# A change to a kernel

A Trainium2 kernel in raw Bass. Each change is traced through the code before it is run; then its result is given, and at the end why.

## The inputs

From the reference program:

~~~python
D_MODEL = 1024
BATCH = 1
SEQ = 256
DEPTH = 4
GRID_W = 64
CTX_LEN = 256
N_MIXERS = 3
Q_BLOCK = 128
ROPE_THETA = 10000.0
EPS = 1e-6
NEG_INF = -1e30
CONV_WIDTH = 3
N_MOD = 6
A_HEADS = 8
A_KV_HEADS = 2
A_HEAD_DIM = D_MODEL // A_HEADS
FILTER_BANDS = 16
FILTER_EMB_DIM = 1 + 2 * FILTER_BANDS
FILTER_WIDTH = 64
FILTER_SIN_FREQ = 1.0
DECAY_TARGET = 1e-2
DECAY_FAST_PCT = 0.3
DECAY_SLOW_PCT = 1.5
C_HEADS = 16
C_KV_HEADS = 2
C_HEAD_DIM = D_MODEL // C_HEADS
WINDOW = 128
D_FF = 2816
N_A = (DEPTH + 2) // 3
N_B = (DEPTH + 1) // 3
N_C = DEPTH // 3
kernel_name = "hybrid_interleaved_dit_ctx_prefix"
_drawn_inputs = setup_inputs
def setup_inputs(seed: int = 0) -> dict:
    key = jax.random.key(seed)
    ks = iter(jax.random.split(key, 40))
    def nrm(shape, scale=1.0):
        return jax.random.normal(next(ks), shape, jnp.float32) * scale
    d = D_MODEL
    a_cols = (A_HEADS + 2 * A_KV_HEADS) * A_HEAD_DIM
    c_cols = (C_HEADS + 2 * C_KV_HEADS) * C_HEAD_DIM
    return {
        'x': nrm((BATCH, SEQ, d)),
        'c': nrm((BATCH, d)),
        'ctx': nrm((BATCH, CTX_LEN, d)),
        'c_ctx': nrm((d,)),
        'mod_w': nrm((DEPTH, d, N_MOD * d), d ** -0.5),
        'mod_b': nrm((DEPTH, N_MOD * d), 0.02),
        'norm_g': 1.0 + nrm((DEPTH, 4, d), 0.05),
        'ffn_w_up': nrm((DEPTH, d, 2 * D_FF), d ** -0.5),
        'ffn_conv_w': nrm((DEPTH, CONV_WIDTH, D_FF), CONV_WIDTH ** -0.5),
        'ffn_conv_b': nrm((DEPTH, D_FF), 0.02),
        'ffn_w_down': nrm((DEPTH, D_FF, d), D_FF ** -0.5),
        'a_w_qkv': nrm((N_A, d, a_cols), d ** -0.5),
        'a_q_gain': 1.0 + nrm((N_A, A_HEAD_DIM), 0.05),
        'a_k_gain': 1.0 + nrm((N_A, A_HEAD_DIM), 0.05),
        'a_w_out': nrm((N_A, A_HEADS * A_HEAD_DIM, d), (A_HEADS * A_HEAD_DIM) ** -0.5),
        'b_w_in': nrm((N_B, d, 3 * d), d ** -0.5),
        'b_b_in': nrm((N_B, 3 * d), 0.02),
        'b_conv_w': nrm((N_B, CONV_WIDTH, 3 * d), CONV_WIDTH ** -0.5),
        'b_conv_b': nrm((N_B, 3 * d), 0.02),
        'b_f_w1': nrm((N_B, FILTER_EMB_DIM, FILTER_WIDTH), FILTER_EMB_DIM ** -0.5),
        'b_f_b1': nrm((N_B, FILTER_WIDTH), 0.1),
        'b_f_w2': nrm((N_B, FILTER_WIDTH, FILTER_WIDTH), FILTER_WIDTH ** -0.5),
        'b_f_b2': nrm((N_B, FILTER_WIDTH), 0.1),
        'b_f_w3': nrm((N_B, FILTER_WIDTH, FILTER_WIDTH), FILTER_WIDTH ** -0.5),
        'b_f_b3': nrm((N_B, FILTER_WIDTH), 0.1),
        'b_f_w4': nrm((N_B, FILTER_WIDTH, 2 * d), FILTER_WIDTH ** -0.5),
        'b_skip': nrm((N_B, d)),
        'b_w_out': nrm((N_B, d, d), d ** -0.5),
        'b_b_out': nrm((N_B, d), 0.02),
        'c_w_qkv': nrm((N_C, d, c_cols), d ** -0.5),
        'c_b_qkv': nrm((N_C, c_cols), 0.02),
        'c_sink': nrm((N_C, C_HEADS)),
        'c_w_out': nrm((N_C, C_HEADS * C_HEAD_DIM, d), (C_HEADS * C_HEAD_DIM) ** -0.5),
        'c_b_out': nrm((N_C, d), 0.02),
    }
def setup_inputs(seed=0):
    import zlib
    import numpy as np
    out = dict(_drawn_inputs(seed))
    spreads = {}
    factors = {'ffn_conv_b': 4.547,
     'a_q_gain': 4.871,
     'a_k_gain': 4.345,
     'b_b_in': 3.776,
     'b_conv_b': 4.085,
     'b_b_out': 23.629,
     'c_b_qkv': 4.864,
     'c_sink': 8.0,
     'c_b_out': 4.963}
    for name, (base, spread) in spreads.items():
        noise = np.random.default_rng([zlib.crc32(name.encode()), seed]).standard_normal(out[name].shape)
        drawn = base * np.exp(spread * noise) if base else spread * noise
        out[name] = jnp.asarray(drawn.astype(out[name].dtype))
    for name, factor in factors.items():
        out[name] = (out[name] * factor).astype(out[name].dtype)
    return out
~~~

## The kernel

This version passes the check below. Parts that the changes do not touch are left out, as marked.

~~~python
import math
from contextlib import ExitStack
import numpy as np
import concourse.bass as bass
from concourse import mybir
F32 = mybir.dt.float32
F32R = mybir.dt.float32r
ALU = mybir.AluOpType
ACT = mybir.ActivationFunctionType
AX = mybir.AxisListType
P = 128
D = 1024
KT = D // P
SEQ = 256
CTX = 256
TOK = SEQ + CTX
DEPTH = 4
GRID_W = 64
DFF = 2816
FM = DFF // P
EPS = 1e-6
TW = 256
A_HEADS, A_KV, A_DH = 8, 2, 128
C_HEADS, C_KV, C_DH = 16, 2, 64
# ... lines 25 to 28 left out
KIND = [i % 3 for i in range(DEPTH)]
# ... lines 30 to 38 left out
NPAR = -(-_n // P)
TILES = []
FIRST = {}
# ... lines 42 to 121 left out
def build(nc, a, out):
    es = ExitStack()
    with es:
        def sem(name):
            return es.enter_context(nc.semaphore(name))
        slab_words = 54400
        es.enter_context(nc.sbuf_tensor("slab", [P, slab_words + 8], F32))
# ... lines 129 to 137 left out
        H = place("h", [P, KT, TOK])
# ... lines 139 to 153 left out
        MA = place("mod_acc", [P, 2, 2, TW])
        par = place("par", [P, NPAR * P])
# ... lines 156 to 160 left out
        small = place("small", [P, 2, 5, 4])
        sinkb = place("sink", [P, C_HEADS])
# ... lines 163 to 171 left out
                assert at + n <= M_END, name
                got.append(place(name, shape, at=at))
                at += n
            return got
        OM, R1, R2, TC = region(("o_mixer", [P, KT, TOK], 0), ("rstd_o", [P, TOK], None),
                                ("rstd_h", [P, TOK], None), ("normed", [P, KT, TOK], None))
# ... lines 178 to 185 stand in the diff
            ("decay", [P, 2, D], None), ("f_w4", [P, D], None), ("f_w", [P, 4 * FW], None), ("f_b", [P, 3], None))
        YS, VX, IF = region(("y_spec", [P, 2, 4, 512], 4 * (16 * TOK + 5 * D + 12 * P)),
                            ("x1v_tok", [P, 2, 2, 512], None), ("idft", [P, 4, SEQ], None))
        FA = place("f_act", [P, 2, SEQ], at=SQ_AT)
        FT = place("f_arg", [P, 2, SEQ], at=SQ_AT + 8 * SEQ)
        VC = place("v_conv", [P, 2, TOK], at=MA_AT)
# ... lines 192 to 194 left out
        maskT = RC[:, 2 * TOK + 5 * P:ROPE_COLS].rearrange("p (b k) -> p b k", b=2)
        lo4 = es.enter_context(nc.psum_tensor("lo4", [P, 4, 512], F32))
        stat = es.enter_context(nc.psum_tensor("stat", [P, 512], F32))
        modp = es.enter_context(nc.psum_tensor("modp", [P, 512], F32))
        hi2 = es.enter_context(nc.psum_tensor("hi2", [P, 2, 512], F32))
        bank = [lo4[:, 0, :], lo4[:, 1, :], lo4[:, 2, :], lo4[:, 3, :], stat[:, :], modp[:, :], hi2[:, 0, :], hi2[:, 1, :]]
        raw_in = [sem("raw_in0"), sem("raw_in1")]
        hi_ready, lo_ready, tile_done = sem("hi_ready"), sem("lo_ready"), sem("tile_done")
        mod_in = [sem("mod_in0"), sem("mod_in1")]
        mod_step, mod_reduced, mod_final = sem("mod_step"), sem("mod_reduced"), sem("mod_final")
        rows_in, rows_clear, const_in, x_in, tab_in = (sem("rows_in"), sem("rows_clear"), sem("const_in"),
                                                       sem("x_in"), sem("tab_in"))
        start_in = sem("start_in")
        consts_set, par_turned, par_ready, silu_ready = (sem("consts_set"), sem("par_turned"), sem("par_ready"),
                                                         sem("silu_ready"))
        x_turned, h_loaded = sem("x_turned"), sem("h_loaded")
        sq_ready, stat_step, root_ready, rstd_ready = (sem("sq_ready"), sem("stat_step"), sem("root_ready"),
                                                       sem("rstd_ready"))
        on_dve, on_pool, h_ready = sem("on_dve"), sem("on_pool"), sem("h_ready")
        hn_dve, hn_pool, uf_ready, uh_ready, u_ready = (sem("hn_dve"), sem("hn_pool"), sem("uf_ready"),
                                                        sem("uh_ready"), sem("u_ready"))
        o_ready = sem("o_ready")
        tap0, tap1, conv_done, silu_done = sem("tap0"), sem("tap1"), sem("conv_done"), sem("silu_done")
        mf_ready, mh_ready, ml_ready = sem("mf_ready"), sem("mh_ready"), sem("ml_ready")
        out_turned, out_copied, out_stored = sem("out_turned"), sem("out_copied"), sem("out_stored")
# ... lines 220 to 227 stand in the diff
        f_mm, f_arg, f_sin, f_h, f_spec, f_sev = (sem("f_mm"), sem("f_arg"), sem("f_sin"), sem("f_h"), sem("f_spec"),
                                                  sem("f_sev"))
        c_turned, c_vt_act, c_vt_dve, c_fwd, c_prod, c_y = (sem("c_turned"), sem("c_vt_act"), sem("c_vt_dve"),
                                                            sem("c_fwd"), sem("c_prod"), sem("c_y"))
        c_inv, c_skip, c_gated, c_hi, c_lo = sem("c_inv"), sem("c_skip"), sem("c_gated"), sem("c_hi"), sem("c_lo")
        dve_chain = sem("dve_chain")
        NL = [TOK if i < DEPTH - 1 else SEQ for i in range(DEPTH)]
        def col(name, r, n=1):
            return par[:, ROW0[name] + r:ROW0[name] + r + n]
        ATT = [i for i in range(DEPTH) if KIND[i] != 1]
        EV = {i: 12 if KIND[i] == 0 else 10 for i in ATT}
        HEADS = {i: A_HEADS if KIND[i] == 0 else C_HEADS for i in ATT}
        VCH = {i: 2 if KIND[i] == 0 else 1 for i in ATT}
        def ahead(per, i):
            return sum(per[j] for j in ATT if j < i)
        def turns_ahead(i):
            return 10 * len([j for j in ATT if j < i])
        def norms_ahead(i):
            return 10 * len([j for j in ATT if j < i and KIND[j] == 0])
        PAIRS = []
        for i in range(DEPTH):
            PAIRS += [("in", i, t) for t in range(12 if KIND[i] == 1 else 6)]
            PAIRS += [("out", i, t) for t in range(4)]
            PAIRS += [("up", i, t) for t in range(FM)]
            PAIRS += [("down", i, t) for t in range(4)]
        PAIR0 = {(ph, i): q for q, (ph, i, t) in enumerate(PAIRS) if t == 0}
        def released(q):
            ph, i, t = PAIRS[q]
            if ph == "in" and KIND[i] == 0:
                return q_evac, ahead(EV, i) + 2 * t + 2
            if ph == "in" and KIND[i] == 2:
                return q_evac, ahead(EV, i) + (2 * t + 2 if t < 4 else t + 5)
            if ph == "in":
                return z_evac, 2 * t + 2
            if ph == "out":
                return o_ready, 2 * i * KT + 2 * t + 2
            if ph == "down":
                return o_ready, (2 * i + 1) * KT + 2 * t + 2
            return (conv_done, i * FM + t + 2) if t % 2 == 0 else (mf_ready, i * FM + t + 1)
# ... lines 267 to 278 stand in the diff
        def _(sp):
            sp.wait_ge(rows_clear, 1)
            for name, k in ROWS:
                src = a[name]
                flat = src.rearrange({1: "(r q) -> r q", 2: "a (r q) -> (a r) q",
# ... lines 284 to 312 left out
            sp.dma_start(sinkb[:, :], a["c_sink"].broadcast_to([P, C_HEADS])).then_inc(start_in, 16)
# ... lines 314 to 331 left out
        def _(pe):
            mm = nc.tensor.matmul
            def reduce_mod(k):
                layer, r = divmod(k, 2 * MB)
                if r == 0 and layer > 0:
                    pe.wait_ge(mod_final, layer)
                pe.wait_ge(mod_step, 8 * (k + 1))
                for v in range(2):
                    for cc in range(2):
                        at = v * NMOD * KT + (r // 2) * 2 + cc
                        last = mm(modp[:, at:at + 1], MA[:, k % 2, v, cc * P:(cc + 1) * P], ones[:, 0:1],
                                  start=(r % 2 == 0 and v == 0 and cc == 0), stop=(r % 2 == 1), skip_group_check=True)
                last.then_inc(mod_reduced, 1)
            def tile(n, q, N, hi, lo, first, last, kt0=0, arrive=None, fresh=False):
# ... lines 346 to 352 left out
                for k in range(nr):
                    if arrive:
                        arrive(kt0 + k)
                    for m in range(w // P):
# ... lines 357 to 361 left out
                        ins = mm(o, l3[:, k, c], x, start=False, stop=(last and k == nr - 1))
# ... lines 363 to 365 left out
                ins.then_inc(tile_done, 1)
# ... lines 367 to 369 left out
            def stat_chunk(seq, c, N):
# ... lines 371 to 374 left out
                mm(bank[4][:, 0:N], ones[:, :], SQ[:, s % 2, 0:N], start=(c == 0), stop=(c == KT - 1)).then_inc(stat_step, 1)
            pe.wait_ge(const_in, 16)
            pe.wait_ge(rows_in, 16 * N_ROW_DMAS)
            for t in range(NPAR):
                last = nc.tensor.transpose(bank[6 + t // 4][:, (t % 4) * P:(t % 4 + 1) * P], PR[:, t, :], ident)
            last.then_inc(par_turned, 1)
            pe.wait_ge(x_in, 64)
            for c in range(KT):
                if c >= 4:
                    pe.wait_ge(h_loaded, c - 3)
                for t in range(4):
                    last = nc.tensor.transpose(bank[c % 4][:, t * P:(t + 1) * P], XR[:, t, c * P:(c + 1) * P], ident)
                last.then_inc(x_turned, 1)
# ... lines 388 to 390 left out
            def turn_q(i, r):
                g = turns_ahead(i) + r
                N = NL[i] if r < 8 else TOK
# ... lines 394 to 398 left out
                if KIND[i] == 0:
                    pe.wait_ge(q_evac, ahead(EV, i) + r + 1)
                    mm(bank[4 + r % 2][:, 0:N], ones[:, :], SQ[:, r % 2, 0:N], start=True, stop=True)
                    mm(bank[6 + r % 2][:, 0:N], rope_mat(0), QK[:, r, 0:N], start=True, stop=True).then_inc(q_turned, 1)
                elif r < 8:
                    pe.wait_ge(q_evac, ahead(EV, i) + r + 1)
                    mm(bank[6 + r % 2][:, 0:N], rope_mat(0), QK[:, r, 0:N], start=True, stop=True).then_inc(q_turned, 1)
                else:
                    pe.wait_ge(q_evac, ahead(EV, i) + 9)
                    mm(bank[4 + r % 2], rope_mat(1 + 2 * (r - 8)), QK[:, 8, :], start=True, stop=True)
                    mm(bank[6 + r % 2], rope_mat(2 + 2 * (r - 8)), QK[:, 8, :], start=True, stop=True).then_inc(q_turned, 1)
            def turn_v(i, j):
                pe.wait_ge(q_evac, ahead(EV, i) + EV[i] - VCH[i] + j + 1)
                pe.wait_ge(q_roped, turns_ahead(i) + 9 + j)
                src = QK[:, EV[i] - VCH[i] + j, :]
                for t in range(4):
                    last = nc.tensor.transpose(bank[4 + j][:, t * P:(t + 1) * P], src[:, t * P:(t + 1) * P], ident)
                last.then_inc(v_turned, 1)
            def attention(i):
                G, A = ahead(HEADS, i), KIND[i] == 0
                ctx = NL[i] == TOK
                part = A_HEADS // A_KV if A else C_HEADS // C_KV
                def scores(h):
                    g = G + h
                    if h == 0:
# ... lines 424 to 430 stand in the diff
                        ps = slice(64 * (h % 2), 64 * (h % 2) + 64)
                        q, k = QK[ps, h // 2, :], KD[ps, h // part, :]
# ... lines 433 to 438 stand in the diff
                    last.then_inc(s_ready, 1)
                def turn(h):
                    g = G + h
                    pe.wait_ge(s_norm, g + 1)
                    if h == 0:
                        pe.wait_ge(*released(PAIR0["out", i] - 2))
                        pe.wait_ge(*released(PAIR0["out", i] - 1))
                    else:
                        pe.wait_ge(p_ev_lat, g)
                        if ctx:
                            pe.wait_ge(p_ev_ctx, CTXG(i) + h)
                    for kt in range(4):
                        for b in range(2):
                            last = nc.tensor.transpose(bank[kt // 2][:, (kt % 2) * SEQ + b * P:(kt % 2) * SEQ + (b + 1) * P],
                                                       PB[:, h % 2, b, kt * P:(kt + 1) * P], ident)
                    if ctx:
                        for kt in range(2):
                            for b in range(2):
                                last = nc.tensor.transpose(bank[2][:, kt * CTX + b * P:kt * CTX + (b + 1) * P],
                                                           PB[:, h % 2, 2, b * CTX + kt * P:b * CTX + (kt + 1) * P], ident)
                    last.then_inc(p_turned, 1)
                def pv(h):
                    g = G + h
                    if h > 0:
                        pe.wait_ge(ao_lo, g)
# ... lines 464 to 475 stand in the diff
                for h in range(HEADS[i]):
# ... lines 477 to 483 stand in the diff
                        pe.wait_ge(tab_in, TAB_AT[1])
                        pe.wait_ge(mod_final, 2)
                        mm(bank[6][0:FW, 0:SEQ], FWT[0:FEMB, 0:FW], FA[0:FEMB, 0, :], start=True, stop=True).then_inc(f_mm, 1)
                    else:
                        pe.wait_ge(f_sin, t)
                        w = FW if t == 1 else 2 * FW
                        mm(bank[6][0:w, 0:SEQ], FWT[0:FW, t * FW:t * FW + w], FA[0:FW, t % 2, :], start=True,
                           stop=True).then_inc(f_mm, 1)
                elif t < 7:
# ... lines 493 to 496 left out
                    for d in range(2):
                        ps = slice(FW * d, FW * d + FW)
                        last = mm(bank[6 + d], FA[ps, 1, tt * P:(tt + 1) * P], W4[ps, hf * 512:(hf + 1) * 512],
                                  start=True, stop=True)
                    last.then_inc(f_mm, 1)
                else:
                    pe.wait_ge(f_h, 4)
                    for x in range(2 * (t - 7), 2 * (t - 7) + 2):
# ... lines 505 to 509 left out
                        for kt in range(2):
                            last = mm(bank[6 + x % 2], DF[:, kt, blk * P:(blk + 1) * P], src[:, kt, hf * 512:(hf + 1) * 512],
                                      start=(kt == 0), stop=(kt == 1))
                        last.then_inc(f_spec, 1)
            def long_conv():
                def turn(w):
# ... lines 516 to 522 left out
                    for tt in range(2):
                        for c in range(4):
                            last = nc.tensor.transpose(bank[4 + tt][:, c * P:(c + 1) * P],
                                                       XV[:, 4 * hf + c, st * SEQ + tt * P:st * SEQ + (tt + 1) * P], ident)
                    last.then_inc(c_turned, 1)
                def forward(w):
# ... lines 529 to 534 left out
                    for j in range(4):
                        for tt in range(2):
                            last = mm(bank[j], DF[:, tt, j * P:(j + 1) * P], VX[:, w % 2, tt, :],
                                      start=(tt == 0), stop=(tt == 1))
                    last.then_inc(c_fwd, 1)
                def inverse(w):
# ... lines 541 to 546 left out
                    for c in range(4):
                        for j in range(4):
                            last = mm(bank[6 + c // 2][:, (c % 2) * SEQ:(c % 2 + 1) * SEQ], YS[:, w % 2, j, c * P:(c + 1) * P],
                                      IF[:, j, :], start=(j == 0), stop=(j == 3))
                    last.then_inc(c_inv, 1)
# ... lines 552 to 560 left out
            for i in range(DEPTH):
# ... lines 562 to 573 left out
                else:
# ... lines 575 to 584 left out
                    attention(i)
                    G, per = ahead(HEADS, i), HEADS[i] // KT
                    arrive = lambda k, G=G, per=per: pe.wait_ge(ao_lo, G + per * (k + 1))
                n0, q0 = FIRST["out", i], PAIR0["out", i]
# ... lines 589 to 598 left out
                n0, q0 = FIRST["up", i], PAIR0["up", i]
                for t in range(FM):
# ... lines 601 to 603 left out
                n0, q0 = FIRST["down", i], PAIR0["down", i]
                for t in range(12):
                    pair, third = divmod(t, 3)
                    n = n0 + t
                    tile(n, q0 + pair, N, MH, ML, third == 0, third == 2, kt0=8 * third,
                         arrive=(lambda k, b=i * FM: pe.wait_ge(ml_ready, b + k + 1)) if pair == 0 else None)
                    end_mods(n)
# ... lines 611 to 618 stand in the diff
                t, g = divmod(x, 2)
                for c in range(4):
                    if t == 0:
                        pe.wait_ge(h_ready, (2 * DEPTH - 1) * KT + 4 * g + c + 1)
                    last = nc.tensor.transpose(bank[x][:, c * P:(c + 1) * P], H[:, 4 * g + c, t * P:(t + 1) * P], ident)
                last.then_inc(out_turned, 1)
        @block.scalar
        def _(act):
            f = nc.scalar.activation
            def hi(n):
# ... lines 629 to 634 left out
                f(WH[:, n % 2, 0:words], RAW[:, n % 2, 0:words], ACT.Copy).then_inc(hi_ready, 1)
# ... lines 636 to 640 left out
            def root(seq, dst, N):
                act.wait_ge(stat_step, KT * (seq + 1))
                f(dst[:, 0:N], bank[4][:, 0:N], ACT.Sqrt, scale=1.0 / D, bias=eps[:, :]).then_inc(root_ready, 1)
            def pre_norm(i, w, N):
# ... lines 645 to 652 left out
                for c in range(KT):
                    act.wait_ge(uf_ready, k * KT + c + 1)
                    f(UH[:, c, 0:N], TC[:, c, 0:N], ACT.Copy).then_inc(uh_ready, 1)
            def o_chunks(seq, t, q, dst, N, bias):
                for m in range(2):
# ... lines 658 to 662 left out
                    else:
                        square(seq, c, src, N)
                        f(dst[:, c, 0:N], src, ACT.Copy).then_inc(o_ready, 1)
# ... lines 666 to 669 left out
            for c in range(KT):
                act.wait_ge(x_turned, c + 1)
                f(H[:, c, :], bank[c % 4], ACT.Copy).then_inc(h_loaded, 1)
            hi(0)
            hi(1)
            def attention_in(i):
                n0, q0, A = FIRST["in", i], PAIR0["in", i], KIND[i] == 0
# ... lines 677 to 686 left out
                for t in range(6):
# ... lines 688 to 690 left out
                    if A:
                        for m in range(2):
                            c = 2 * t + m
                            N = NL[i] if c < 8 else TOK
                            src = bank[b0 + m][:, 0:N]
                            if c < 10:
# ... lines 697 to 700 left out
                                f(QK[:, c, 0:N], src, ACT.Copy, scale=gain).then_inc(q_evac, 1)
                            else:
                                f(QK[:, c, :], src, ACT.Copy).then_inc(q_evac, 1)
# ... lines 704 to 709 left out
            def attention(i):
                G, A = ahead(HEADS, i), KIND[i] == 0
                ctx = NL[i] == TOK
                scale = (A_DH if A else C_DH) ** -0.5
                nE = 4 if ctx else 2
                def exps(h):
                    g, sl = G + h, small[:, h % 2, :, :]
# ... lines 717 to 723 stand in the diff
                            dst = PB[:, h % 2, b, :]
                            src, sc = (bank[6 + b], scale) if A else (SM[:, b, :], 1.0)
                        else:
                            dst = PB[:, h % 2, 2, (b - 2) * CTX:(b - 1) * CTX]
                            src, sc = bank[4][:, (b - 2) * CTX:(b - 1) * CTX], scale
                        last = f(dst, src, ACT.Exp, scale=sc, bias=nm, accum_out=acc)
                    if not A:
                        last = f(sl[:, 4, 0:nE], sl[:, 1, 0:nE], ACT.Exp, bias=sinkb[:, h:h + 1])
                    last.then_inc(s_exp, 1)
# ... lines 733 to 741 stand in the diff
                    if A:
                        f(UH[:, h, 0:N], bank[3][:, 0:N], ACT.Copy).then_inc(ao_hi, 1)
                    else:
                        ps = slice(64 * (h % 2), 64 * (h % 2) + 64)
# ... lines 746 to 755 stand in the diff
                    act.wait_ge(tile_done, n0 + t + 1)
                    hi(n0 + t + 2)
                    for m in range(2):
                        c = 2 * t + m
                        if t < 4:
                            cm, dst = c, X0[:, c, :]
# ... lines 762 to 769 left out
                        f(dst, CV[:, m, :], ACT.Identity, scale=col("b_conv_w", 3 * KT + cm),
# ... lines 771 to 775 left out
                    elif t >= 7:
                        for x in range(2 * (t - 7), 2 * (t - 7) + 2):
                            j, hf = divmod(x, 2)
                            act.wait_ge(f_spec, x + 1)
                            f(BF[:, j, hf * 512:(hf + 1) * 512], bank[6 + x % 2], ACT.Copy).then_inc(f_sev, 1)
            def long_conv():
                def vt(w):
# ... lines 783 to 785 left out
                    f(VX[:, w % 2, 0, :], bank[4], ACT.Copy).then_inc(c_vt_act, 1)
                def part(w):
                    hf, st = divmod(w, 2)
                    for c in range(4):
                        act.wait_ge(c_gated, 4 * w + c + 1)
                        f(UH[:, 4 * hf + c, st * SEQ:(st + 1) * SEQ], XV[:, 4 * hf + c, st * SEQ:(st + 1) * SEQ],
                          ACT.Copy).then_inc(c_hi, 1)
# ... lines 793 to 800 left out
            for i in range(DEPTH):
# ... lines 802 to 817 left out
                for s in range(FM // 2):
# ... lines 819 to 821 left out
                    for m in range(2):
                        c = 2 * s + m
                        if c >= 2:
                            act.wait_ge(ml_ready, i * FM + c - 1)
                        f(CV[:, m, 0:N], bank[2 * ((q0 + 2 * s) % 2) + m][:, 0:N], ACT.Identity,
                          scale=col("ffn_conv_w", (3 * i + 1) * FM + c), bias=col("ffn_conv_b", i * FM + c)).then_inc(tap0, 1)
                    for m in range(2):
                        c = 2 * s + m
                        act.wait_ge(conv_done, i * FM + c + 1)
# ... lines 831 to 850 left out
        def _(dve):
            tt, ts, stt = nc.vector.tensor_tensor, nc.vector.tensor_scalar, nc.vector.scalar_tensor_tensor
            chained = [0]
            def link(ins):
                chained[0] += 1
                ins.then_inc(dve_chain, 1)
                dve.wait_ge(dve_chain, chained[0])
# ... lines 858 to 877 left out
            def finish_mod(i):
                dve.wait_ge(mod_reduced, 2 * MB * (i + 1))
                W = NMOD * KT
                for v in range(2):
                    ins = tt(modv[:, v, :], modp[:, v * W:(v + 1) * W], col("mod_b", i * W, W), ALU.add)
                link(ins)
                for v in range(2):
# ... lines 885 to 889 left out
                    ins = tt(coef[:, v, 3, :], m[5], g[3], ALU.mult)
# ... lines 891 to 896 left out
            def residual(i, w, O, N):
# ... lines 898 to 902 left out
                for c in range(KT):
# ... lines 904 to 909 left out
                    for v in range(N // SEQ):
                        s = slice(v * SEQ, (v + 1) * SEQ)
                        ins = stt(H[:, c, s], TC[:, c, s], coef[:, v, 1 + 2 * w, c:c + 1], H[:, c, s], ALU.mult, ALU.add)
                    ins.then_inc(h_ready, 1)
            def pre_norm(i, w, N):
                k, seq = 2 * i + w, 4 * i + 2 * w
                rstd(seq, R2, N)
                def normed(c):
                    tt(TC[:, c, 0:N], H[:, c, 0:N], R2[:, 0:N], ALU.mult).then_inc(hn_dve, 1)
# ... lines 919 to 922 left out
                for c in range(KT):
# ... lines 924 to 929 left out
                    for v in range(N // SEQ):
                        s = slice(v * SEQ, (v + 1) * SEQ)
                        ins = ts(TC[:, c, s], TC[:, c, s], coef[:, v, 2 * w, c:c + 1],
                                 modv[:, v, 3 * w * KT + c:3 * w * KT + c + 1], ALU.mult, ALU.add)
                    ins.then_inc(uf_ready, 1)
# ... lines 935 to 941 left out
            nc.vector.tensor_copy(par[:, 512:NPAR * P], bank[7][:, 0:NPAR * P - 512]).then_inc(par_ready, 2)
# ... lines 943 to 949 left out
            def rope(i, t):
                for r in (2 * t, 2 * t + 1):
# ... lines 952 to 960 left out
                    if KIND[i] == 0:
                        dve.wait_ge(q_cos, QCOS(i) + r + 1)
                        link(tt(tmp, tmp, QK[:, r, 0:N], ALU.add))
                        tt(QK[:, r, 0:N], tmp, CV[:, r % 2, 0:N], ALU.mult).then_inc(q_roped, 1)
                    elif r < 8:
                        dve.wait_ge(q_cos, QCOS(i) + r + 1)
                        tt(QK[:, r, 0:N], tmp, QK[:, r, 0:N], ALU.add).then_inc(q_roped, 1)
                    else:
                        link(tt(KD[:, r - 8, :], bank[4 + r % 2], cosT, ALU.mult))
                        tt(KD[:, r - 8, :], KD[:, r - 8, :], tmp, ALU.add).then_inc(q_roped, 1)
            def attention_in(i):
                n0 = FIRST["in", i]
# ... lines 973 to 978 left out
                for j in range(VCH[i]):
                    dve.wait_ge(v_turned, ahead(VCH, i) + j + 1)
                    if KIND[i] == 0:
                        nc.vector.tensor_copy(VT[:, :, j * P:(j + 1) * P],
                                              bank[4 + j].rearrange("p (k d) -> p k d", k=4)).then_inc(v_ready, 1)
                    else:
                        src = bank[4].rearrange("p (k g d) -> p k g d", k=4, g=2)
                        dst = VT[:, :, :].rearrange("p k (g u d) -> p k g u d", g=2, u=2)
                        for u in range(2):
                            ins = nc.vector.tensor_copy(dst[:, :, :, u, :], src)
                        ins.then_inc(v_ready, 1)
            def attention(i):
                G, A = ahead(HEADS, i), KIND[i] == 0
                ctx = NL[i] == TOK
                scale = (A_DH if A else C_DH) ** -0.5
                nE = 4 if ctx else 2
# ... lines 995 to 1045 stand in the diff
                C1 = 6.28125
                MAGIC = 1.5 * 2.0 ** 23
                for t in range(12):
                    lo(n0 + t + 2)
                    for m in range(2):
                        c = 2 * t + m
# ... lines 1052 to 1059 left out
                        link(stt(d3[:, :, 1:SEQ], z3[:, :, 0:SEQ - 1], col("b_conv_w", cm), d3[:, :, 1:SEQ], ALU.mult, ALU.add))
                        ins = stt(d3[:, :, 0:SEQ - 1], z3[:, :, 1:SEQ], col("b_conv_w", 6 * KT + cm), d3[:, :, 0:SEQ - 1],
                                  ALU.mult, ALU.add)
                        if t >= 4 and isv:
                            link(ins)
                            xv = XV[:, 2 * s + m, :]
                            tt(xv, xv, dst, ALU.mult).then_inc(z_conv, 1)
                        else:
                            ins.then_inc(z_conv, 1)
                    if t < 3:
# ... lines 1070 to 1074 left out
                        link(ts(x, bank[6][0:w, 0:SEQ], FBI[0:w, t:t + 1], None, ALU.add))
                        link(ts(n, x, 1.0 / TWO_PI, MAGIC, ALU.mult, ALU.add))
# ... lines 1077 to 1079 left out
                        ts(x, x, 3.1415925, -3.1415925, ALU.min, ALU.max).then_inc(f_arg, 1)
                    elif t < 7:
# ... lines 1082 to 1090 left out
                        stt(HD[:, blk, s], HD[:, blk, s], -2.0, HS[:, blk, s], ALU.mult, ALU.add).then_inc(f_h, 1)
            def long_conv():
# ... lines 1093 to 1097 left out
                def products(w):
# ... lines 1099 to 1106 left out
                    for b in range(2):
                        re, im, re2 = BF[:, b, s], BF[:, 2 + b, s], BF[:, 4 if b == 0 else 1, s]
                        ar, ai = bank[b], bank[2 + b]
                        tt(YS[:, w % 2, b, :], ar, re, ALU.mult).then_inc(c_prod, 1)
                        if w > 0:
                            dve.wait_ge(c_y, 4 * (w - 1) + 2 * b + 1)
                        tt(tmp[2 * b], ai, im, ALU.mult).then_inc(c_prod, 1)
                        tt(YS[:, w % 2, 2 + b, :], ar, im, ALU.mult).then_inc(c_prod, 1)
                        if w > 0:
                            dve.wait_ge(c_y, 4 * (w - 1) + 2 * b + 2)
                        tt(tmp[2 * b + 1], ai, re2, ALU.mult).then_inc(c_prod, 1)
                def skip(w):
                    hf, st = divmod(w, 2)
                    dve.wait_ge(c_inv, w + 1)
                    for c in range(4):
                        x = XV[:, 4 * hf + c, st * SEQ:(st + 1) * SEQ]
                        stt(x, x, col("b_skip", 4 * hf + c), bank[6 + c // 2][:, (c % 2) * SEQ:(c % 2 + 1) * SEQ],
                            ALU.mult, ALU.add).then_inc(c_skip, 1)
# ... lines 1125 to 1133 left out
            for i in range(DEPTH):
# ... lines 1135 to 1153 left out
                for s in range(FM // 2):
# ... lines 1155 to 1157 left out
                    for m in range(2):
                        c = 2 * s + m
                        dve.wait_ge(tap0, i * FM + c + 1)
                        stt(conv[m][:, :, 1:SEQ], gate[m][:, :, 0:SEQ - 1], col("ffn_conv_w", 3 * i * FM + c),
                            conv[m][:, :, 1:SEQ], ALU.mult, ALU.add).then_inc(tap1, 1)
                    for m in range(2):
                        c = 2 * s + m
                        dve.wait_ge(tap1, i * FM + c + 1)
                        stt(conv[m][:, :, 0:SEQ - 1], gate[m][:, :, 1:SEQ], col("ffn_conv_w", (3 * i + 2) * FM + c),
                            conv[m][:, :, 0:SEQ - 1], ALU.mult, ALU.add).then_inc(conv_done, 1)
# ... lines 1168 to 1170 left out
                    for m in range(2):
                        c = 2 * s + m
                        dve.wait_ge(tile_done, n0 + 2 * s + 2)
                        dve.wait_ge(silu_done, i * FM + c + 1)
                        tt(CV[:, m, 0:N], CV[:, m, 0:N], bank[2 * ((q0 + 2 * s + 1) % 2) + m][:, 0:N],
                           ALU.mult).then_inc(mf_ready, 1)
                    for k in mods_at(n0 + 2 * s + 1):
                        mod(k)
                n0 = FIRST["down", i]
                for t in range(12):
                    lo(n0 + t + 2)
                    for k in mods_at(n0 + t):
# ... lines 1183 to 1192 left out
        def _(pool):
            tt = nc.gpsimd.tensor_tensor
            nc.gpsimd.memset(PR[:, :, :], 0.0).then_inc(rows_clear, 1)
            def residual(i, w, O, N):
                k, seq = 2 * i + w, 4 * i + 2 * w + 1
                pool.wait_ge(rstd_ready, seq + 1)
                for c in range(1, KT, 2):
                    tt(TC[:, c, 0:N], O[:, c, 0:N], R1[:, 0:N], ALU.mult).then_inc(on_pool, 1)
            def pre_norm(i, w, N):
                seq = 4 * i + 2 * w
                pool.wait_ge(rstd_ready, seq + 1)
                for c in range(1, KT, 2):
                    tt(TC[:, c, 0:N], H[:, c, 0:N], R2[:, 0:N], ALU.mult).then_inc(hn_pool, 1)
            def attention_in(i):
                pool.wait_ge(*((tab_in, TAB_AT[i]) if i else (start_in, 32)))
                for r in range(10 if KIND[i] == 0 else 8):
# ... lines 1209 to 1224 stand in the diff
                def y(w):
                    tmp = [SQ[:, 0, :], SQ[:, 1, :], CV[:, 0, :], CV[:, 1, :]]
                    for b in range(2):
                        pool.wait_ge(c_prod, 8 * w + 4 * b + 2)
                        y = YS[:, w % 2, b, :]
                        tt(y, y, tmp[2 * b], ALU.subtract).then_inc(c_y, 1)
                        pool.wait_ge(c_prod, 8 * w + 4 * b + 4)
                        y = YS[:, w % 2, 2 + b, :]
                        tt(y, y, tmp[2 * b + 1], ALU.add).then_inc(c_y, 1)
                def gate(w):
                    hf, st = divmod(w, 2)
                    s = slice(st * SEQ, (st + 1) * SEQ)
                    for c in range(4):
                        pool.wait_ge(c_skip, 4 * w + c + 1)
                        tt(XV[:, 4 * hf + c, s], XV[:, 4 * hf + c, s], X0[:, 4 * hf + c, s], ALU.mult).then_inc(c_gated, 1)
# ... lines 1240 to 1248 left out
            def load_tables(i):
                pool.wait_ge(tile_done, FIRST["in", i])
                if KIND[i] == 0:
                    pool.dma_start(RC[:, 0:2 * TOK + P], a["k_rope_a"]).then_inc(tab_in, 16)
                elif KIND[i] == 2:
                    pool.dma_start(RC[:, :], a["k_rope_c"]).then_inc(tab_in, 16)
            def load_filter():
                pool.wait_ge(u_ready, 2 * KT + KT)
                for dst, src in ((FA[0:FEMB, 0, :], a["k_zt"]), (FWT[0:FEMB, 0:FW], a["b_f_w1"][0]),
# ... lines 1258 to 1263 left out
                                 (W4[0:FW, :], a["b_f_w4"][0, :, 0:D]), (W4[FW:2 * FW, :], a["b_f_w4"][0, :, D:2 * D]),
# ... lines 1265 to 1267 left out
            for i in range(DEPTH):
                N = NL[i]
                if i > 0:
                    load_tables(i)
                pre_norm(i, 0, TOK)
                if KIND[i] == 1:
                    load_filter()
# ... lines 1275 to 1281 stand in the diff
                    pool.wait_ge(mh_ready, i * FM + c + 1)
                    tt(ML[:, c, 0:N], CV[:, c % 2, 0:N], MH[:, c, 0:N].bitcast(F32), ALU.subtract).then_inc(ml_ready, 1)
                residual(i, 1, OF, N)
SLAB_AT = 8320
ROPE_COLS = 2 * TOK + 5 * P + 2 * TOK
N_ROW_DMAS = sum((ROW0[name] + k - 1) // P - ROW0[name] // P + 1 for name, k in ROWS)
# ... lines 1288 to 1293 stand in the diff
        "a_w_qkv", "a_q_gain", "a_k_gain", "a_w_out", "b_w_in", "b_b_in", "b_conv_w", "b_conv_b", "b_f_w1", "b_f_b1",
        "b_f_w2", "b_f_b2", "b_f_w3", "b_f_b3", "b_f_w4", "b_skip", "b_w_out", "b_b_out", "c_w_qkv", "c_b_qkv",
        "c_sink", "c_w_out", "c_b_out"]
def kernel(**inputs):
    import concourse.bacc as bacc
# ... lines 1299 to 1305 left out
    out = nc.dram_tensor("out_0", (1, SEQ, D), F32, kind="ExternalOutput").ap()
# ... lines 1307 to 1309 left out
~~~

## The check

Each version is built for the chip and then run in the instruction-level simulator with its race detector on. The run must end, and the outputs must be finite and agree with the reference within bounds. A version can fail by a data race, a semaphore race, a deadlock, NaN or inf, wrong values, a read of memory that it has not written, or a refusal by the build. The simulator fills memory that was never written with NaN and refuses most reads of bytes that still belong to an earlier tile.

## Change 1, to the kernel above

~~~diff
--- before.py
+++ after.py
@@ -178,8 +178,8 @@
         (QK, KD, VT, RT, RC, SM, PB, PT, XR, PR) = region(
             ("qkv", [P, 12, TOK], 0), ("k_dup", [P, C_KV, TOK], None), ("v_tok", [P, 4, 2 * P], None),
             ("rope_tmp", [P, 2, TOK], None), ("rope_tab", [P, ROPE_COLS], None), ("scores", [P, 2, TOK], None),
-            ("probs", [P, 2, 3, TOK], None), ("probs_t", [P, 3, TOK], None),
-            ("x_rows", [P, 4, D], None), ("par_rows", [P, NPAR, P], None))
+            ("probs", [P, 2, 3, TOK], None), ("probs_t", [P, 2, 3, TOK], None),
+            ("x_rows", [P, 4, D], 4 * (26 * TOK + ROPE_COLS)), ("par_rows", [P, NPAR, P], None))
         (X0, XV, BF, DF, HS, HD, DC, W4, FWT, FBI) = region(
             ("x0", [P, KT, TOK], 0), ("x1v", [P, KT, TOK], None), ("filter_spec", [P, 5, D], None),
             ("dft", [P, 2, 6 * P], None), ("h_sum", [P, 2, D], None), ("h_diff", [P, 2, D], None),
@@ -220,8 +220,8 @@
         q_evac, q_sq, q_turned, q_root, q_cos, q_roped = (sem("q_evac"), sem("q_sq"), sem("q_turned"), sem("q_root"),
                                                           sem("q_cos"), sem("q_roped"))
         v_turned, v_ready = sem("v_turned"), sem("v_ready")
-        s_ready, s_masked, s_max, s_exp, s_inv, s_norm = (sem("s_ready"), sem("s_masked"), sem("s_max"), sem("s_exp"),
-                                                          sem("s_inv"), sem("s_norm"))
+        s_ready, s_masked, s_max, s_exp, s_norm = (sem("s_ready"), sem("s_masked"), sem("s_max"), sem("s_exp"),
+                                                   sem("s_norm"))
         p_turned, p_ev_lat, p_ev_ctx, pv_done, ao_hi, ao_lo = (sem("p_turned"), sem("p_ev_lat"), sem("p_ev_ctx"),
                                                                sem("pv_done"), sem("ao_hi"), sem("ao_lo"))
         z_evac, z_tap, z_conv = sem("z_evac"), sem("z_tap"), sem("z_conv")
@@ -267,12 +267,15 @@
         def mods_at(n):
             for i in range(DEPTH - 1):
                 k = 2 * MB * (i + 1)
-                if FIRST["out", i] <= n < FIRST["out", i] + 2:
-                    return [k + n - FIRST["out", i]]
-                if FIRST["up", i] <= n < FIRST["down", i]:
-                    return [k + 2 + n - FIRST["up", i]]
-                if FIRST["down", i] <= n < FIRST["down", i] + 12:
-                    return [k + 24 + 2 * (n - FIRST["down", i]), k + 25 + 2 * (n - FIRST["down", i])]
+                t = n - FIRST["out", i]
+                if 0 <= t < 3:
+                    return [k + 2 * t, k + 2 * t + 1]
+                t = n - FIRST["up", i]
+                if 0 <= t < FM:
+                    return [k + 6 + t]
+                t = n - FIRST["down", i]
+                if 0 <= t < 10:
+                    return [k + 6 + FM + 2 * t, k + 7 + FM + 2 * t]
             return []
         block = es.enter_context(nc.Block())
         @block.sync
@@ -424,7 +427,7 @@
                         pe.wait_ge(q_roped, turns_ahead(i) + 10)
                         pe.wait_ge(v_ready, ahead(VCH, i) + VCH[i])
                     else:
-                        pe.wait_ge(s_exp, g)
+                        pe.wait_ge(*((s_exp, g) if A else (s_masked, MASKED(i) + h)))
                     if A:
                         q, k = QK[:, h, :], QK[:, 8 + h // part, :]
                     else:
@@ -433,6 +436,8 @@
                     for b in range(2):
                         last = mm(bank[6 + b], q[:, b * P:(b + 1) * P], k[:, 0:TOK], start=True, stop=True)
                     if ctx:
+                        if h > 0:
+                            pe.wait_ge(s_exp, g)
                         for b in range(2):
                             last = mm(bank[4][:, b * CTX:(b + 1) * CTX], q[:, SEQ + b * P:SEQ + (b + 1) * P],
                                       k[:, SEQ:TOK], start=True, stop=True)
@@ -464,12 +469,12 @@
                     vc = (h // part) * P
                     pe.wait_ge(p_ev_lat, g + 1)
                     for kt in range(4):
-                        last = mm(bank[3][:, 0:SEQ], VT[:, kt, vc:vc + P], PT[:, kt // 2, (kt % 2) * SEQ:(kt % 2 + 1) * SEQ],
+                        last = mm(bank[3][:, 0:SEQ], VT[:, kt, vc:vc + P], PT[:, h % 2, kt // 2, (kt % 2) * SEQ:(kt % 2 + 1) * SEQ],
                                   start=(kt == 0), stop=(kt == 3))
                     if ctx:
                         pe.wait_ge(p_ev_ctx, CTXG(i) + h + 1)
                         for kt in range(2):
-                            last = mm(bank[3][:, SEQ:TOK], VT[:, 2 + kt, vc:vc + P], PT[:, 2, kt * CTX:(kt + 1) * CTX],
+                            last = mm(bank[3][:, SEQ:TOK], VT[:, 2 + kt, vc:vc + P], PT[:, h % 2, 2, kt * CTX:(kt + 1) * CTX],
                                       start=(kt == 0), stop=(kt == 1))
                     last.then_inc(pv_done, 1)
                 scores(0)
@@ -477,7 +482,9 @@
                     if h + 1 < HEADS[i]:
                         scores(h + 1)
                     turn(h)
-                    pv(h)
+                    if h > 0:
+                        pv(h - 1)
+                pv(HEADS[i] - 1)
             def filter_stage(t):
                 if t < 3:
                     if t == 0:
@@ -611,8 +618,6 @@
                     if third == 0 and pair > 0:
                         stat_chunk(4 * i + 3, 2 * pair - 2, N)
                         stat_chunk(4 * i + 3, 2 * pair - 1, N)
-                for k in mods_at(n0 + 10)[-1:] + mods_at(n0 + 11):
-                    reduce_mod(k)
                 stat_chunk(4 * i + 3, 6, N)
                 stat_chunk(4 * i + 3, 7, N)
             for x in range(4):
@@ -717,7 +722,6 @@
                     act.wait_ge(s_max, g + 1)
                     if h >= 2:
                         act.wait_ge(p_turned, g - 1)
-                        act.wait_ge(s_inv, g - 1)
                     for b in range(nE):
                         nm, acc = sl[:, 1, b:b + 1], sl[:, 2, b:b + 1]
                         if b < 2:
@@ -733,9 +737,9 @@
                 def evac(h):
                     g = G + h
                     act.wait_ge(p_turned, g + 1)
-                    if h > 0:
-                        act.wait_ge(pv_done, g)
-                    f(PT[:, 0:2, :], lo4[:, 0:2, :], ACT.Copy).then_inc(p_ev_lat, 1)
+                    if h > 1:
+                        act.wait_ge(pv_done, g - 1)
+                    f(PT[:, h % 2, 0:2, :], lo4[:, 0:2, :], ACT.Copy).then_inc(p_ev_lat, 1)
                 def o_hi(h):
                     g, N = G + h, NL[i]
                     act.wait_ge(pv_done, g + 1)
@@ -746,10 +750,12 @@
                         f(UH[ps, h // 2, 0:N], bank[3][ps, 0:N], ACT.Copy).then_inc(ao_hi, 1)
                 exps(0)
                 for h in range(HEADS[i]):
+                    evac(h)
                     if h + 1 < HEADS[i]:
                         exps(h + 1)
-                    evac(h)
-                    o_hi(h)
+                    if h > 0:
+                        o_hi(h - 1)
+                o_hi(HEADS[i] - 1)
             def hyena_in():
                 n0, q0 = FIRST["in", 1], PAIR0["in", 1]
                 for t in range(12):
@@ -995,51 +1001,59 @@
                 def maxima(h):
                     g, sl = G + h, small[:, h % 2, :, :]
                     dve.wait_ge(s_ready, g + 1)
-                    if not A:
-                        if h > 0:
-                            dve.wait_ge(s_exp, g)
-                        link(stt(SM[:, :, :], hi2[:, :, :], scale, maskT, ALU.mult, ALU.add))
-                    elif h >= 2:
-                        dve.wait_ge(s_exp, g - 1)
-                    ins = nc.vector.tensor_reduce(sl[:, 0, 0:2], SM[:, :, :] if not A else hi2[:, :, :], AX.X, ALU.max)
+                    if h >= 2 or (h and not A):
+                        dve.wait_ge(s_exp, g - 1 if A else g)
+                    if A:
+                        ins = nc.vector.tensor_reduce(sl[:, 0, 0:2], hi2[:, :, :], AX.X, ALU.max)
+                    else:
+                        for b in range(2):
+                            ins = nc.vector.tensor_tensor_reduce(SM[:, b, :], hi2[:, b, :], maskT[:, b, :], scale, -3e38,
+                                                                 ALU.add, ALU.max, sl[:, 0, b:b + 1])
+                        ins.then_inc(s_masked, 1)
                     if ctx:
                         ins = nc.vector.tensor_reduce(sl[:, 0, 2:4], bank[4].rearrange("p (b k) -> p b k", b=2), AX.X, ALU.max)
-                    link(ins)
                     if A:
+                        link(ins)
                         ts(sl[:, 1, 0:nE], sl[:, 0, 0:nE], -scale, None, ALU.mult).then_inc(s_max, 1)
                     else:
                         if ctx:
+                            link(ins)
                             link(ts(sl[:, 0, 2:4], sl[:, 0, 2:4], scale, None, ALU.mult))
+                        dve.wait_ge(s_masked, MASKED(i) + h + 1)
                         ts(sl[:, 1, 0:nE], sl[:, 0, 0:nE], sinkb[:, h:h + 1], -1.0, ALU.max, ALU.mult).then_inc(s_max, 1)
-                def invert(h):
+                def normalise(h):
                     g, sl = G + h, small[:, h % 2, :, :]
                     dve.wait_ge(s_exp, g + 1)
                     if not A:
                         link(tt(sl[:, 2, 0:nE], sl[:, 2, 0:nE], sl[:, 4, 0:nE], ALU.add))
-                    if h >= 2:
-                        dve.wait_ge(s_norm, g - 1)
-                    nc.vector.reciprocal(sl[:, 3, 0:nE], sl[:, 2, 0:nE]).then_inc(s_inv, 1)
+                    link(nc.vector.reciprocal(sl[:, 3, 0:nE], sl[:, 2, 0:nE]))
+                    for b in range(nE):
+                        p = PB[:, h % 2, b, :] if b < 2 else PB[:, h % 2, 2, (b - 2) * CTX:(b - 1) * CTX]
+                        ins = ts(p, p, sl[:, 3, b:b + 1], None, ALU.mult)
+                    ins.then_inc(s_norm, 1)
                 def evac(h):
                     g = G + h
                     if ctx:
                         dve.wait_ge(p_turned, g + 1)
-                        if h > 0:
-                            dve.wait_ge(pv_done, g)
-                        nc.vector.tensor_copy(PT[:, 2, :], bank[2]).then_inc(p_ev_ctx, 1)
+                        if h > 1:
+                            dve.wait_ge(pv_done, g - 1)
+                        nc.vector.tensor_copy(PT[:, h % 2, 2, :], bank[2]).then_inc(p_ev_ctx, 1)
                 def o_lo(h):
                     g, N = G + h, NL[i]
                     dve.wait_ge(ao_hi, g + 1)
                     ps, c = (slice(0, P), h) if A else (slice(64 * (h % 2), 64 * (h % 2) + 64), h // 2)
                     tt(UL[ps, c, 0:N], bank[3][ps, 0:N], UH[ps, c, 0:N].bitcast(F32), ALU.subtract).then_inc(ao_lo, 1)
                 maxima(0)
-                invert(0)
+                normalise(0)
                 for h in range(HEADS[i]):
                     if h + 1 < HEADS[i]:
                         maxima(h + 1)
                     evac(h)
                     if h + 1 < HEADS[i]:
-                        invert(h + 1)
-                    o_lo(h)
+                        normalise(h + 1)
+                    if h > 0:
+                        o_lo(h - 1)
+                o_lo(HEADS[i] - 1)
             def hyena_in():
                 n0 = FIRST["in", 1]
                 TWO_PI = 2.0 * math.pi
@@ -1209,16 +1223,6 @@
                     N = NL[i] if r < 8 else TOK
                     pool.wait_ge(q_turned, turns_ahead(i) + r + 1)
                     tt(QK[:, r, 0:N], QK[:, r, 0:N], cosT[:, 0:N], ALU.mult).then_inc(q_cos, 1)
-            def attention(i):
-                G = ahead(HEADS, i)
-                ctx = NL[i] == TOK
-                for h in range(HEADS[i]):
-                    pool.wait_ge(s_inv, G + h + 1)
-                    sl = small[:, h % 2, :, :]
-                    for b in range(4 if ctx else 2):
-                        p = PB[:, h % 2, b, :] if b < 2 else PB[:, h % 2, 2, (b - 2) * CTX:(b - 1) * CTX]
-                        ins = nc.gpsimd.tensor_scalar(p, p, sl[:, 3, b:b + 1], None, ALU.mult)
-                    ins.then_inc(s_norm, 1)
             def long_conv():
                 pool.wait_ge(f_h, 4)
                 pool.dma_start(IF[:, :, :], a["k_idft"].rearrange("(j p) t -> p j t", p=P)).then_inc(tab_in, 16)
@@ -1275,7 +1279,6 @@
                     long_conv()
                 else:
                     attention_in(i)
-                    attention(i)
                 residual(i, 0, OM, N)
                 pre_norm(i, 1, N)
                 for c in range(FM):
@@ -1288,6 +1291,8 @@
 TAB_AT = {1: 16 * 13, 2: 16 * 15, 3: 16 * 16}
 def QCOS(i):
     return sum(10 if KIND[j] == 0 else 8 for j in range(i) if KIND[j] != 1)
+def MASKED(i):
+    return sum(C_HEADS for j in range(i) if KIND[j] == 2)
 def CTXG(i):
     return sum({0: A_HEADS, 1: 0, 2: C_HEADS}[KIND[j]] for j in range(i))
 _INS = ["x", "c", "ctx", "c_ctx", "mod_w", "mod_b", "norm_g", "ffn_w_up", "ffn_conv_w", "ffn_conv_b", "ffn_w_down",
~~~

### Trace

1. Hunks in order.
 - Region: `probs_t` becomes `[P, 2, 3, TOK]`; `x_rows` gets an explicit offset.
 - Semaphore `s_inv` is dropped.
 - `mods_at` is redistributed.
 - PE `scores` waits on `s_masked` for kind C and puts an `s_exp` wait before bank 4.
 - PE `pv` reads `PT[:, h % 2]` and runs one head late.
 - The closing `reduce_mod` calls are dropped.
 - ACT `exps` loses the `s_inv` wait; `evac` uses two PT slots; the loop is reordered.
 - DVE `maxima` uses `tensor_tensor_reduce`; `invert` becomes `normalise`; `evac` and `o_lo` are shifted.
 - Pool `attention` is removed.
 - `MASKED` is added.

2. Placement, in units of TOK=512 words. `qkv` 12, `k_dup` 2, `v_tok` 2 and `rope_tmp` 2 give 18. ROPE_COLS = 1024+640+1024 = 2688 words = 5.25. `scores` 2 and `probs` 6 follow, so `probs_t` starts at 26 TOK+ROPE_COLS. It now takes 6 TOK, and `x_rows` is placed at the same start with 8 TOK. Do XR and PT collide in time? At start-up XR is read only by the transposes before `x_turned`. PT's first writes are those of ACT's and DVE's `evac(0)`, each behind its own wait for `p_turned` at `g + 1`, an increment PE makes after those transposes. PR starts at 39.25 TOK instead of 42.25, clear of RC (18 to 23.25), so the region's end shrinks.

3. PT spans 31.25 to 37.25 TOK and overlaps layer 1's `h_sum`, `h_diff` and `y_spec`, and perhaps FFN buffers whose placement is left out. Layer 2 and 3 writes to PT follow `p_turned` of that layer, which follows all of PE's earlier layers. Later overwrites follow the out tiles, behind `pv`. No unordered pair is visible.

4. Modulation counts. 2*MB is 48 (6144/256 = 24, twice). Before: 2+22+24 = 48. After: 3*2=6 for out (k..k+5), 22 for up (k+6..k+27), 10*2=20 for down (k+28..k+47), again 48 with no gap or repeat. `out` has 4 tiles, so t<3 fits.

5. Does dropping the closing reductions lose any? `end_mods` is left out. The removed line reduced the last of tile 10 and both of tile 11, so after tile 11 the old lag was: last of n-2, all but last of n-1. With that lag, down tile 11 reduces the last of down 9, which is index k+47. Tiles 10 and 11 carry none. At the out/up seam, up 0 reduces the last of out 2 (k+5), before up 2 takes up 0 (k+6). Order is kept and `finish_mod` still sees 48 per layer.

6. MA slots with two steps per out tile: step k needs the reduction of k-2. At out 1, k+2 needs k, reduced after PE tile out 1; k+3 needs k+1, reduced within out 2. The down phase already runs this pattern, with `lo(n0 + t + 2)` ahead of the mods. The DVE and SP out-phase lines are left out; nothing printed forms a cycle.

7. PE `scores`, kind C. For h=1 it waits `s_masked >= MASKED(2)+1 = 1`, incremented by the second `tensor_tensor_reduce` of head 0. Both reads of hi2 are then over, and ACT reads `SM` rather than banks 6 and 7. Is bank 4 still being read? `pe.wait_ge(s_exp, g)` stands before the ctx matmuls, and `s_exp` follows `s_max`, hence DVE's bank 4 maximum. For h=15 it waits `s_masked >= 15`, met. Kind A keeps `s_exp` for banks 6 and 7. MASKED(2)=0, and no second C layer exists.

8. `tensor_tensor_reduce` operands: hi2 in PSUM, `maskT` and `SM` in SBUF, accumulator in `small`. One PSUM tensor input, all fp32, is within the Trainium skill's PSUM page rule of at most one PSUM tensor input on VectorE. Is the scale placed before or after the add? With a mask of 0 or a huge negative, scaling by 0.125 either way leaves permitted entries equal and forbidden ones vanishing. The mask values themselves are left out. The start value -3e38 is finite and below every score. The Trainium skill does not say how the builder spells this call; that stays a risk.

9. Reading the new maxima. `ts(sl[:, 1, 0:nE], ...)` follows `dve.wait_ge(s_masked, MASKED(i) + h + 1)`, which covers `sl[:, 0, 0:2]`. The ctx half passes two `link`s. The ScalarE-visible `s_max` comes from that last `ts`. The Vector page's warning about a stale `[P,1]` statistic on the same engine is met by this wait. `SM` overwrite at h: the condition `(h and not A)` waits `s_exp >= g`, so head h-1 has been read. Kind A at h>=2 waits g-1, freeing slot h%2.

10. `normalise`: waits `s_exp >= g+1`, links the sum and the reciprocal, then scales PB with `sl[:, 3, b:b+1]`. The reciprocal is linked, so the scalar is fresh. `s_norm` rides the last scale. Does removing the `s_inv` wait in ACT expose `small[:, h % 2]`? `exps(h)` waits `p_turned >= g-1`; turn(h-2) waited `s_norm`, which follows the reads of slots 2 and 4. Closed. The removed `s_norm` wait protected Pool's reading of slot 3; DVE now reads it itself, and the next head's linked reciprocal comes after those reads and before the slot is rewritten.

11. PT reuse. ACT `evac(2)` waits `pv_done >= G+1`, meaning pv(0), the last reader of slot 0. At h=7: `pv_done >= G+6`, pv(5). DVE's ctx copy has the same count. pv(h-1) waits `p_ev_lat >= G+h` and the matching ctx count.

12. Banks 0 to 2: turn(h) waits `p_ev_lat >= G+h` and `p_ev_ctx`, so head h-1 is evacuated. Bank 3: pv(h-1) waits `ao_lo >= G+h-1`, so o_lo(h-2) is done. After the loop pv(last) has waited for the last evacuations. Out pairs start at 6, 84 and 120, all even, so the first out tile takes banks 0 and 1; bank 3 comes only after `arrive` has seen every `ao_lo`.

13. Cycle search, middle trip h=3.
 - PE: scores(4) needs s_exp(3), made in ACT trip 2. turn(3) needs s_norm(3), from DVE trip 2, and evac(2), from ACT trip 2. pv(2) needs o_lo(1), from DVE trip 2.
 - ACT: evac(3) needs turn(3). exps(4) needs maxima(4), first in DVE trip 3. o_hi(2) needs pv(2).
 - DVE: maxima(4) needs scores(4). evac(3) needs turn(3). normalise(4) needs exps(4). o_lo(2) needs o_hi(2).
 Every arrow points back or to an earlier item of the trip. First trip: no pv, o_hi or o_lo on any queue. Last trip: tails pv, o_hi, o_lo agree at one per head. No deadlock.

14. Pool now goes from `attention_in` to `residual`, whose first wait is `rstd_ready`, made after the out-phase statistics. It cannot touch OM or TC early. No printed user of `s_inv` remains.

15. Weighing: no definite fault was found. The riskiest new access is PE's rewrite of hi2 for kind C while ACT is still in the previous head's exponentials; `s_masked` and ACT's use of `SM` close it. Residual doubt lies in the fused reduce's call form and the unseen `end_mods`. The forecast is a pass.

Verdict before the run: it passes the check (chance of passing: 77 in 100).

### Result

The version passed the check.

## Why change 1 passed

A near version deadlocked:

~~~text
DeadlockException: Deadlock detected!
simulate(): machine quiescent with 53 timeline(s) still parked — deadlock:
  core 0 I-13736: parked on SemWait { wait: SyncWait { sync_type: semaphore, id: 155, ant_name: Some("s_max"), wait_mode: sem_ge_imm, wait_value: Some(9), wait_reg: None }, receive_overhead_ns: 8 }
  core 0 I-18646: parked on SemWait { wait: SyncWait { sync_type: semaphore, id: 154, ant_name: Some("s_masked"), wait_mode: sem_ge_imm, wait_value: Some(9), wait_reg: None }, receive_overhead_ns: 7 }
[cut]
~~~

From that version to this one:

~~~diff
--- before.py
+++ after.py
@@ -428,5 +428,5 @@
                         pe.wait_ge(v_ready, ahead(VCH, i) + VCH[i])
                     else:
-                        pe.wait_ge(s_exp if A else s_masked, g)
+                        pe.wait_ge(*((s_exp, g) if A else (s_masked, MASKED(i) + h)))
                     if A:
                         q, k = QK[:, h, :], QK[:, 8 + h // part, :]
@@ -1020,5 +1020,5 @@
                             link(ins)
                             link(ts(sl[:, 0, 2:4], sl[:, 0, 2:4], scale, None, ALU.mult))
-                        dve.wait_ge(s_masked, g + 1)
+                        dve.wait_ge(s_masked, MASKED(i) + h + 1)
                         ts(sl[:, 1, 0:nE], sl[:, 0, 0:nE], sinkb[:, h:h + 1], -1.0, ALU.max, ALU.mult).then_inc(s_max, 1)
                 def normalise(h):
@@ -1292,4 +1292,6 @@
 def QCOS(i):
     return sum(10 if KIND[j] == 0 else 8 for j in range(i) if KIND[j] != 1)
+def MASKED(i):
+    return sum(C_HEADS for j in range(i) if KIND[j] == 2)
 def CTXG(i):
     return sum({0: A_HEADS, 1: 0, 2: C_HEADS}[KIND[j]] for j in range(i))
~~~

The easiest place to break was the count on the newly used semaphore `s_masked`. Only kind C heads increment it, through `ins.then_inc(s_masked, 1)` in the `else` branch of `maxima`. The neighbouring attention semaphores use `g = G + h`, which also counts kind A heads. With DEPTH 4 the kinds are 0, 1, 2, 0, so in layer 2 G is 8 while `MASKED(2)` is 0.

The near version waited `dve.wait_ge(s_masked, g + 1)`. At head 0 that asks for 9, but one increment had been issued and no other could follow. The message shows `s_masked` parked at 9, and `s_max` parked at 9, likely the wait in ACT's `exps(0)`. The DVE `ts` that would raise `s_max` from 8 to 9 sits behind the blocked wait. PE's old wait would ask for 9 at head 1, also too many; the printed `s_masked` line names no engine, and its wait value of 9 fits either wait.

This version waits for `MASKED(i) + h + 1`: 1 at head 0, 16 at head 15. PE asks for `MASKED(i) + h`: 1 at head 1, 15 at head 15. Each count is met by exactly the `maxima` calls it needs. PE may then rewrite `hi2`, because both fused reduces have read it and ACT's latent exponentials read `SM`. The rule, that a wait counts only increments actually issued, comes from the code and the message.

The trace in hindsight. Step 7 decided it: it ran PE's `s_masked` counts for heads 1 and 15 with MASKED(2)=0. Step 9 quoted the DVE wait that the near version got wrong. Neither mentioned that G is 8 there.

Step 3's overlap list is short: PT's last quarter TOK, 37 to 37.25, also meets `decay` and `x1v_tok`.

Step 5 inferred the lag of `end_mods` from the removed line. Step 6 rested partly on left-out lines, and step 8 on unseen mask values. The pass settles, for the build and simulator, the call form of `tensor_tensor_reduce`, the mask and scale result, and the modulation schedule. A chip run of this version is not run.

To carry over. When a new semaphore is incremented in only one layer kind, recount every wait on it from its own increments, starting at the first head of that layer, rather than reusing a running index that includes other kinds.
